# A change to a kernel

A Trainium2 kernel in Tile. Each change is traced through the code before it is run; then its result is given, and at the end why.

## The inputs

From the reference program:

~~~python
D_MODEL = 2048
BATCH = 1
SEQ = 256
DEPTH = 2
HEAD_DIM = 128
MIX_WIDTH = D_MODEL
GDN_HEADS = MIX_WIDTH // (2 * HEAD_DIM)
GDN_WIDTH = GDN_HEADS * HEAD_DIM
LRU_WIDTH = MIX_WIDTH - GDN_WIDTH
LRU_BLOCK = HEAD_DIM
LRU_BLOCKS = LRU_WIDTH // LRU_BLOCK
FOX_HEADS = MIX_WIDTH // (2 * HEAD_DIM)
FOX_WIDTH = FOX_HEADS * HEAD_DIM
MOBA_HEADS = (MIX_WIDTH - FOX_WIDTH) // HEAD_DIM
MOBA_WIDTH = MOBA_HEADS * HEAD_DIM
CONV_WIDTH = 4
GDN_CHUNK = 64
LRU_C = 8.0
FOX_Q_BLOCK = 128
MOBA_BLOCK = 256
MOBA_TOPK = 3
MOBA_Q_CHUNK = 16
ROPE_THETA = 500000.0
ROPE_DIM = HEAD_DIM // 4
D_FF = ((8 * D_MODEL + 3 * 256 - 1) // (3 * 256)) * 256
NORM_EPS = 1e-6
N_EVEN = (DEPTH + 1) // 2
N_ODD = DEPTH // 2
AB_SIZES = (GDN_WIDTH, GDN_WIDTH, GDN_WIDTH, GDN_WIDTH, GDN_HEADS, GDN_HEADS, LRU_WIDTH, LRU_WIDTH)
AB_IN = 4 * GDN_WIDTH + 2 * GDN_HEADS + 2 * LRU_WIDTH
CD_SIZES = (FOX_WIDTH, FOX_WIDTH, FOX_WIDTH, FOX_HEADS, MOBA_WIDTH, MOBA_WIDTH, MOBA_WIDTH)
~~~

The reference program's inputs, by name, type and shape:

~~~text
x: float32 [1, 256, 2048]
ab_norm: float32 [1, 2048]
ab_w_in: float32 [1, 2048, 6160]
ab_conv_qkv: float32 [1, 4, 3072]
ab_a_log: float32 [1, 8]
ab_dt_bias: float32 [1, 8]
ab_out_norm: float32 [1, 128]
ab_lru_conv_w: float32 [1, 4, 1024]
ab_lru_conv_b: float32 [1, 1024]
ab_lru_wa: float32 [1, 8, 128, 128]
ab_lru_ba: float32 [1, 1024]
ab_lru_wx: float32 [1, 8, 128, 128]
ab_lru_bx: float32 [1, 1024]
ab_lru_lambda: float32 [1, 1024]
ab_w_out: float32 [1, 2048, 2048]
cd_norm: float32 [1, 2048]
cd_w_in: float32 [1, 2048, 6152]
cd_f_bias: float32 [1, 8]
cd_w_out: float32 [1, 2048, 2048]
ffn_norm: float32 [2, 2048]
ffn_w_gate: float32 [2, 2048, 5632]
ffn_w_up: float32 [2, 2048, 5632]
ffn_w_down: float32 [2, 5632, 2048]
final_norm: float32 [2048]
~~~

## The kernel

This version passes the check below. Parts that the changes do not touch are left out, as marked.

~~~python
import concourse.bass as bass
from concourse import mybir
from concourse.mybir import dt
F32, F32R, I32 = dt.float32, dt.float32r, dt.int32
AF = mybir.ActivationFunctionType
ALU = mybir.AluOpType
AX = mybir.AxisListType
PSUM = bass.MemoryType.PSUM
D = 2048
T = 256
NK = D // 128
NH = 8
# ... lines 13 to 24 left out
_TABS = [("ident", 128), ("e16", 16), ("e8", 8), ("ones", 128), ("vm", 128), ("u", 128), ("mz", 128), ("mpos", 128),
         ("ml", 32), ("i16", 16), ("half", 2)]
# ... lines 27 to 33 left out
    def tile(self, *a, **k):
        return self.pool.tile(*a, **k)
def body(tc, A, out):
# ... lines 37 to 42 left out
    res = pool("res", 1)
    wr = pool("wr", 3)
    wh = pool("wh", 4)
    wl = pool("wl", 3)
    acc = pool("acc", 4, space=PSUM)
    msp = pool("msp", 4, space=PSUM)
    mx, ogp, fp = Phase(), Phase(), Phase()
    loads, more, big, few = [0], [], ["t2", 4], [5]
    spot = {}
    def phase(mixer):
        st = ExitStack()
        sub = lambda name, bufs: st.enter_context(tc.tile_pool(name=name, bufs=bufs))
        ogp.pool = sub("og" if mixer else "hid", 3 if mixer else 1)
        fp.pool = ogp.pool if mixer else sub("fp", 1)
        mx.pool = sub("mx" if mixer else "fx", 1)
# ... lines 58 to 63 left out
    X = res.tile([128, NK, 2, T], F32R, name="X", tag="X")
# ... lines 65 to 71 left out
    for _ in range(2):
# ... lines 73 to 75 left out
    def rsqrt(y, x, tmp):
# ... lines 77 to 79 left out
        for _ in range(3):
# ... lines 81 to 102 left out
    def start(gen, pace=2):
        if next(gen, tasks) is not tasks:
            tasks.append([count[0], gen, pace])
    def step(t):
        tasks.remove(t)
        if next(t[1], tasks) is not tasks:
            tasks.append([count[0], *t[1:]])
# ... lines 110 to 115 left out
    def need(what):
        while what not in done:
            step(tasks[0])
# ... lines 119 to 129 left out
    def load(src):
# ... lines 131 to 134 left out
            raw = wr.tile([128, 1024], F32, name="raw")
        nc.sync.dma_start(raw, src)
# ... lines 137 to 143 left out
    def unit(src):
        return split(load(src))
    def wstat(src, wide=False, mid=None, spare=False):
        n = 2 if wide else 1
        P = ms([128, n, T], "Pw") if spare else acc.tile([128, n, T], F32, name="Pw", tag="acc")
        for u in range(2):
            hi, lo = (t.rearrange("p (k n) -> p k n", n=128) for t in unit(src[u]))
            for kk in range(8):
                k = 8 * u + kk
                if wide:
                    PE.matmul(P.rearrange("p a b -> p (a b)"), hi[:, kk], X[:, k].rearrange("p a b -> p (a b)"),
                              start=k == 0, stop=False)
                else:
                    PE.matmul(P[:, 0], hi[:, kk], X[:, k, 0], start=k == 0, stop=False)
                    PE.matmul(P[:, 0], hi[:, kk], X[:, k, 1], start=False, stop=False)
                PE.matmul(P[:, 0], lo[:, kk], X[:, k, 0], start=False, stop=k == NK - 1)
# ... lines 160 to 163 left out
    def first(src, n, w):
        m = T + n * 128
        xw = [h.rearrange("p a b -> p (a b)")] + [ogp.tile([128, 4 * D // 2], F32, name=f"xw{i}", tag="og") for i in range(3)]
        xw = [t[:, 0:4 * m].rearrange("p (k n) -> p k n", n=m) for t in xw]
        Ps = [acc.tile([128, T], F32, name="Pw", tag="acc") for _ in range(n)]
        for a, b in [(k, k + 1) for k in range(6)] + [(k, k + 2) for k in range(6, NK, 2)]:
            nc.sync.dma_start(xw[a // 4][:, a % 4:a % 4 + b - a], src[:, a:b])
# ... lines 171 to 173 left out
        for u in range(NK // 2):
            hi = wh.tile([128, 1024], F32R, name="whi")
            lo = wl.tile([128, 1024], F32R, name="wlo")
            for a, b in [(0, 1), (1, 2)] if u < 3 else [(0, 2)]:
                ks = range(2 * u + a, 2 * u + b)
                for k in ks:
                    x = xw[k // 4][:, k % 4, 0:T]
                    S.activation(X[:, k, 0], x, AF.Copy, scale=w[:, k:k + 1])
                    V.scalar_tensor_tensor(out=X[:, k, 1], in0=x, scalar=w[:, k:k + 1], in1=X[:, k, 0].bitcast(F32),
# ... lines 183 to 191 left out
                for k in ks:
                    for i, P in enumerate(Ps):
                        ws = slice((k % 2 * n + i) * 128, (k % 2 * n + i + 1) * 128)
                        PE.matmul(P, hi[:, ws], X[:, k, 0], start=k == 0, stop=False)
                        PE.matmul(P, hi[:, ws], X[:, k, 1], start=False, stop=False)
                        PE.matmul(P, lo[:, ws], X[:, k, 0], start=False, stop=k == NK - 1)
# ... lines 198 to 224 left out
    def xstat(xk, srcs, tail=0):
        Ps = [acc.tile([128, 512], F32, name=f"Px{t}", tag="acc") for t in range(2)]
        n = len(srcs) * 2
        held = []
        for u, src in enumerate(srcs):
            w = [t.rearrange("p (k n) -> p k n", n=512) for t in unit(src)]
            held.append((u, w))
# ... lines 232 to 255 left out
    def to_x(g, w, late=False):
        if late:
            yield
        for kt in range(4 * g, 4 * g + 4):
# ... lines 260 to 264 left out
            S.activation(X[:, kt, 0], P, AF.Copy, scale=w[:, kt:kt + 1])
            V.scalar_tensor_tensor(out=X[:, kt, 1], in0=P, scalar=w[:, kt:kt + 1], in1=X[:, kt, 0].bitcast(F32),
                                   op0=ALU.mult, op1=ALU.subtract)
    def rstd(P=None):
# ... lines 269 to 271 left out
        if P is None:
            V.tensor_reduce(out=x, in_=ssp, axis=AX.X, op=ALU.add)
# ... lines 274 to 287 left out
    def summed(Y, p, last, w):
        def f():
            for t in range(2):
                for c in range(2):
                    hs = h[:, t, (2 * p + c) * 512:(2 * p + c + 1) * 512]
                    V.tensor_tensor(out=hs, in0=Y.F[t, c], in1=hs, op=ALU.add)
            for c in range(2):
                sumsq(2 * p + c)
        def turned(g):
            def f():
                start(to_x(g, w), 1)
                if g == 3:
                    finish()
            return f
        at = [(last.plain[1 + 3 * c], 0) for c in range(2)] if p == 0 else [(Y.plain[-1], 0)] * 2
        return [(Y.plain[-1], 0, f)] + [(*z, turned(2 * p + c)) for c, z in enumerate(at)]
    def norm_then(w):
        def f(g):
            sumsq(g)
            start(to_x(g, w, late=True))
            if g == 3:
                finish()
        return f
    def combine(f, r=None):
        c = (spot["cc4"]() if "cc4" in spot else
             mx.tile([128, 4, 2, 128], F32, name="cc4", **(dict(tag="a", bufs=1) if more else dict(tag="ha", bufs=2))))
# ... lines 314 to 324 left out
    def combine_x(x4, r=None):
        f = (spot["cf"]() if "cf" in spot else
             mx.tile([128, 4, T], F32, name="cf", **(dict(tag="de", bufs=1) if more else dict(tag="hb", bufs=2))))
        V.tensor_tensor(out=f, in0=x4[:, :, 0].bitcast(F32), in1=x4[:, :, 1].bitcast(F32), op=ALU.add)
        return run(combine([f[:, :, t * 128:(t + 1) * 128] for t in range(2)], r))
# ... lines 330 to 333 left out
    class Mix:
        def __init__(self, src, x, comb, nd, pool, tag, first=False):
            self.pool, self.tag, self.comb, self.ns = pool, tag, comb, len(comb)
            self.n = 2 * (nd - self.ns)
            self.F, self.left = {}, {}
            self.src, self.x = src, x
            sevens = [self.seven(m) for m in comb]
            self.early = [y[i] for i in range(4) for y in sevens]
            self.direct = [y[i] for i in range(4, 7) for y in sevens]
            self.plain = [self.simple(i, u, first) for m in range(nd) if m not in comb for u in (2 * m, 2 * m + 1) for i in range(2)]
            self.after = []
        def bank(self, t, i):
            if (t, i) not in self.F:
                self.F[t, i] = self.pool.tile([128, 512], F32, name=f"F{t}{i}", tag=self.tag)
                self.left[t, i] = [0, self.ns, self.ns + self.n + self.ns * (t * i == 0)]
# ... lines 349 to 362 left out
        def simple(self, i, u, first):
# ... lines 364 to 367 left out
            return Step("first" if first else "raw",
                        lambda raw: nc.sync.dma_start(raw, self.src(i, u)), use, unit=(i, use))
        def seven(self, m):
            b = {}
            cx = lambda i: lambda kk: [self.comb[m]()[:, j, i, kk] for j in range(2)]
            q = lambda j, t: lambda kk: self.xs(4 * m + 2 * j + kk, t)
            src = self.src
            def get(name, i, u):
                def f(raw):
                    b[name] = raw
                    nc.sync.dma_start(raw, src(i, u))
                return f
            def first_sum():
                V.tensor_tensor(out=b["b11"], in0=b["b11"], in1=b["b12"], op=ALU.add)
                G.dma_start(b["b12"], src(1, 2 * m + 1), accum_op=ALU.add)
# ... lines 383 to 386 left out
            def third_sum():
                G.dma_start(b["b11"], src(0, 2 * m + 1), accum_op=ALU.add)
            y = [Step("ha", get("b11", 0, 2 * m), lambda w: self.add(0, 0, q(0, 0), w)),
                 Step("hb", get("b12", 1, 2 * m), lambda w: self.add(0, 1, cx(0), w), first_sum),
                 Step("hc", get("b22", 1, 2 * m + 1), lambda w: self.add(1, 1, cx(2), w), second_sum, third_sum),
                 Step(None, None, lambda w: self.add(1, 0, cx(1), w), lambda: b["b12"]),
                 Step(None, None, lambda w: self.add(0, 1, cx(3), w), lambda: b["b22"]),
# ... lines 394 to 398 left out
        def middle(self):
            o = {}
            F = self.F
            def copy():
                o["d"] = spot["de"]() if "de" in spot else mx.tile([128, 2, 512], F32, name="de", tag="de", bufs=1)
# ... lines 404 to 414 left out
            n = self.ns
            return [(self.early[n - 1], 1, copy), (self.early[3 * n - 1], 1, sums), (self.early[3 * n - 1], 2, back),
                    (self.early[4 * n - 1], 1, last)]
    def by_halves(last):
        held = []
        def use(y, i, f):
            def g(w):
                held.append((i, f, w))
                if len(held) == len(last):
                    for t in range(2):
                        for i1, f1, w1 in sorted(held, key=lambda z: z[0]):
                            f1(w1, (t,))
# ... lines 427 to 429 left out
    def held_order(blocks):
        order = []
        for Y in blocks:
            by_halves(Y.plain[-3:])
            d, body = list(Y.direct), list(Y.plain)
            order += Y.early
            while d or body:
                order += d[:2] + body[:1]
                d, body = d[2:], body[1:]
        return order
    def stream(order, puts, guard=None, wide=2, small=0, tight=None):
        at = [0, 0, 0]
        where = {id(y): k for k, y in enumerate(order)}
        g = None
        other = lambda tag, k: spot[tag](k) if tag in spot else fp.tile([128, 1024], F32R, name=tag, tag=tag, bufs=2)
        slots, turn = {}, [0]
        bufs = dict(wr=3, raw=wide, ha=2, hb=2, hc=2)
        def loads_to(n, must=False):
            while at[2] < min(n, len(order)):
                y = order[at[2]]
                if y.tag:
                    extra = y.tag == "raw" and turn[0] % 5 in ((1, 3) if wide == 2 else (1,))
                    tag = y.tag if extra or y.tag in bufs and y.tag != "raw" else "wr"
                    q = slots.setdefault(tag, [])
                    if len(q) == bufs[tag]:
                        k = where[id(q[0])]
# ... lines 456 to 460 left out
                    q.append(y.free)
                    turn[0] += y.tag == "raw"
                    y.raw = (wr.tile([128, 1024], F32, name="raw") if tag == "wr" else
                             spot[tag](at[2]) if tag in spot else
# ... lines 465 to 467 left out
        def ahead(n):
            while at[0] < min(n + 1, len(order)):
                y, k = order[at[0]], at[0]
                loads_to(k + 1, True)
                for z in y.needs:
                    low(where[id(z)])
# ... lines 474 to 481 left out
            while at[1] < min(n, len(order)):
                low(at[1])
        def low(k):
            while at[1] <= k:
                y, j = order[at[1]], at[1]
# ... lines 487 to 492 left out
        for n, y in enumerate(order):
            for f in puts.get(n, []):
# ... lines 495 to 503 left out
        for n in sorted(k for k in puts if k >= len(order)):
            for f in puts[n]:
# ... lines 506 to 508 left out
    def ffn(L, then, fin=None):
        gu, dn = A[f"gu{L}"], A[f"dn{L}"]
        cx, ch, blocks = {}, {}, []
        def turned(Y, hid, j, want):
            o = {}
            def first():
                a = o["a"]
                o["P"] = []
                for t in range(2):
# ... lines 518 to 520 left out
                    o["P"].append((P, hid[:, 4 * j:4 * j + 4, :, t * 128:(t + 1) * 128]))
# ... lines 522 to 538 left out
            return o, [(3, first), (4, second)] + ([(6, part), (8, part), (9, last)] if want else [])
        def values(Y, hid, j, want):
# ... lines 541 to 550 left out
            return [(Y.plain[-1], 0, gate), (Y.plain[-1], 1, product)] + [(Y.plain[-1], *z) for z in later]
        def residual(Y, p):
            def half(i):
                def f():
                    for t in range(2):
                        hs = h[:, t, (2 * p + i) * 512:(2 * p + i + 1) * 512]
                        V.tensor_tensor(out=hs, in0=Y.F[t, i], in1=hs, op=ALU.add)
                return f
            return [(Y.plain[-1], 0, half(0)), (Y.plain[-1], 1, half(1))]
        hid = ogp.tile([128, 16, 2, T], F32R, name="hid", tag="hid")
        b, events = 0, []
        for groups, down in (((0, 2, 2, 2), (2, 2)), ((2, 2, 2, 2), (2, 2)), ((2, 2, 2), (1, 1))):
            piece = len(groups)
            for j in range(piece + 2):
                space = (msp, "ms") if len(blocks) % 2 else (acc, "acc")
                if j < piece:
                    Y = Mix(lambda i, u, b=b: gu[b, u, i], lambda k: X[:, k], {m: lambda m=m: cx[m] for m in range(groups[j])}, 4,
                            *space, first=b == 0)
                    Y.after = values(Y, hid, j, j < max(down))
                    b += 1
                else:
                    p = j - piece
                    Y = Mix(lambda i, u, u0=2 * (b - piece), p=p: dn[2 * p + i, u0 + u], lambda k: hid[:, k],
                            {m: lambda m=m: ch[m] for m in range(down[p])}, piece, *space)
                    Y.after = residual(Y, p)
                blocks.append(Y)
        if fin:
            Y.after = []
            by_halves(Y.plain[-5:])
        order, tail = [], []
        for Y in blocks:
            e = list(Y.early)
            r = -(-len(e) // len(tail)) if tail else 0
            while e or tail:
                order += e[:r] + tail[:1]
                e, tail = e[r:], tail[1:]
            cut = len(Y.plain) - 4 * (Y is not blocks[-1])
            d, body, tail = list(Y.direct), Y.plain[:cut], Y.plain[cut:]
            Y.first = (d + body + tail)[0]
            while d or body:
                order += d[:2] + body[:1]
                d, body = d[2:], body[1:]
            events += (Y.middle() if Y.ns else []) + Y.after
        where = {id(y): k for k, y in enumerate(order)}
        puts = {}
        put = lambda k, *f: puts.setdefault(k, []).extend(f)
        for y, w, f in events:
            put(where[id(y)] + 1 + w, f)
        p0 = [where[id(y)] for y in blocks[0].plain]
        put(p0[5], lambda: cx.update({0: combine_x(X[:, 0:4])}))
        put(p0[8], rstd)
        put(p0[10], lambda: cx.update({1: combine_x(X[:, 4:8])}))
        Z, Y = blocks[-2:]
        q = where[id(Y.first)]
        if fin:
            put(where[id(Z.first)] + 4, lambda: then(None))
            for i in range(4):
                put(q - 5 + i, lambda i=i: then(i, True))
            put(q + 3, lambda: then(0))
            put(q + 5, lambda: then(1))
        else:
            put(q + 2, lambda: then(0), lambda: then(1))
        stream(order, puts, blocks[1].early[0])
        if not fin:
            then(2)
            then(3)
            return
        with tc.manual_schedule(engines={V.engine, S.engine}):
            def add(t, i):
                hs = h[:, t, (2 + i) * 512:(3 + i) * 512]
                V.tensor_tensor(out=hs, in0=Y.F[t, i], in1=hs, op=ALU.add)
            fin(add)
    def small_proj(src, n):
        raw = mx.tile([128, NK, n], F32, name="sraw", tag="t1", bufs=few[0])
        nc.sync.dma_start(raw, src)
        yield
        w = mx.tile([128, NK, 2, n], F32R, name="sw2", tag="t2", bufs=4)
        S.copy(w[:, :, 0], raw)
        V.tensor_sub(w[:, :, 1], raw, w[:, :, 0].bitcast(F32))
        yield
        P = ms([2 * n, 2 * T], "Ps")
        for k in range(NK):
            PE.matmul(P, w[:, k].rearrange("p a b -> p (a b)"), X[:, k].rearrange("p a b -> p (a b)"),
# ... lines 634 to 640 stand in the diff
            for i in range(2):
                PE.matmul(Q[:, t], sp[:, i, t * 128:(t + 1) * 128], e, start=i == 0, stop=i == 1)
        o = mx.tile([128, 2, n], F32, name="so", tag="so", bufs=1)
        for t in range(2):
            V.tensor_scalar_mul(o[:, t], Q[:, t], nrm["rs"][:, t:t + 1])
        return o
    def conv(P, w, bias=None):
        x = mx.tile([128, T], F32, name="cx", tag="cx", bufs=2)
        if len(P.shape) == 3:
            S.copy(x, P[:, 1])
            V.tensor_tensor(out=x, in0=P[:, 0], in1=x, op=ALU.add)
            P = x
        V.tensor_tensor(out=x, in0=P, in1=nrm["rb"], op=ALU.mult)
        c = mx.tile([128, T], F32, name="cv", tag="cv", bufs=4)
        if bias is None:
            S.activation(c, x, AF.Copy, scale=w[:, 3:4])
        else:
            S.activation(c, x, AF.Identity, scale=w[:, 3:4], bias=bias)
        for i in range(1, 4):
            V.scalar_tensor_tensor(out=c[:, i:], in0=x[:, 0:T - i], scalar=w[:, 3 - i:4 - i], in1=c[:, i:],
                                   op0=ALU.mult, op1=ALU.add)
        return c
    def mixer0():
        W = A["w0w"]
        beta = mx.tile([128, 2, NH], F32, name="beta")
        gg = mx.tile([128, 2, NH], F32, name="gg")
        eG = mx.tile([128, 2, 2, NH], F32, name="eG")
        neG = mx.tile([128, NH], F32, name="neG")
        eye = mx.tile([128, 128], F32R, name="eye")
        low = mx.tile([128, 2, 128], F32R, name="low")
        c8 = mx.tile([128, 8], F32, name="c8")
        decs = []
        def gates():
            xs = mx.tile([128, 24], F32, name="xs")
            e = mx.tile([128, 48], F32, name="e")
            y = mx.tile([128, 24], F32, name="y24")
            V.tensor_scalar_mul(xs[:, 16:], cl["lam"], -1.0)
            V.tensor_copy(e[:, 40:], cl["alog"])
            S.copy(eye, tb["ident"])
            for ch in range(2):
                V.tensor_scalar(out=low[:, ch], in0=tb["u"], scalar1=-1.0, scalar2=1e30, op0=ALU.add, op1=ALU.mult)
            ba = yield from small_proj(A["w0s"], 16)
            for t in range(2):
                V.tensor_tensor(out=xs[:, 8 * t:8 * t + 8], in0=ba[:, t, NH:], in1=cl["dtb"], op=ALU.add)
            V.tensor_scalar_mul(e[:, 24:40].rearrange("p (a b) -> p a b", a=2), ba[:, :, 0:NH], -1.0)
            V.scalar_tensor_tensor(out=e[:, 0:24], in0=xs, scalar=-1.0, in1=xs, op0=ALU.mult, op1=ALU.min)
            S.activation(e, e, AF.Exp)
            yield
            b = beta.rearrange("p a b -> p (a b)")
            V.tensor_scalar_add(b, e[:, 24:40], 1.0)
            V.reciprocal(b, b)
            yield from log1p_exp_negabs(y, xs, 24, "sp", e[:, 0:24])
            V.scalar_tensor_tensor(out=y, in0=xs, scalar=0.0, in1=y, op0=ALU.max, op1=ALU.add)
            for t in range(2):
                V.scalar_tensor_tensor(out=gg[:, t], in0=y[:, 8 * t:8 * t + 8], scalar=-1.0, in1=e[:, 40:], op0=ALU.mult, op1=ALU.mult)
            V.tensor_scalar_mul(c8, y[:, 16:], 8.0)
            yield
            yield
            dall = ogp.tile([128, NH * 256 + 32], F32, name="dec", tag="og")
            decs.append(dall[:, 0:NH * 256].rearrange("p (a b c) -> p a b c", a=NH, b=2))
            flat = lambda t: t.rearrange("p a b -> p (a b)")
            vgs = {}
            def rates(hds):
                for hd in hds:
                    vgs[hd] = mx.tile([128, 2, 128], F32, name="vg", tag="t1", bufs=few[0])
                    for ch in range(2):
                        V.tensor_scalar_mul(vgs[hd][:, ch], tb["vm"], gg[:, ch, hd:hd + 1])
            def sums(hds):
                P = ms([128, 2, 2, 128], "Pd")
                for i, hd in enumerate(hds):
                    PE.matmul(flat(P[:, i]), eye, flat(low), start=True, stop=False)
                    for ch in range(2):
                        PE.matmul(P[:, i, ch], vgs[hd][:, ch], tb["u"], start=False, stop=ch == 1)
                S.copy(dall[:, hds[0] * 256:hds[0] * 256 + 512], flat(P.rearrange("p a b c -> p a (b c)")))
            rates((0, 1))
            Pc = ms([128, 2, 16], "Pcum")
            PE.matmul(Pc[:, 0], tb["u"], flat(gg), start=True, stop=True)
            PE.matmul(Pc[:, 1], tb["vm"], flat(gg), start=True, stop=True)
            S.copy(dall[:, NH * 256:], flat(Pc))
            yield
# ... lines 721 to 733 left out
        def lru_tile(n, P, lw):
            R, XI = lsc[0][:, 0], lsc[0][:, 1]
            xc = conv(P, cl["cl"][:, 4 * n:4 * n + 4], cl["clb"][:, n:n + 1])
            for _ in range(3):
# ... lines 738 to 787 left out
        def pair_task(pr):
# ... lines 789 to 793 left out
            for j, hd in enumerate(hds):
                qk = qks[hd]
                for _ in range(1 + j):
# ... lines 797 to 817 left out
            for hh, hd in enumerate(hds, h0):
# ... lines 819 to 832 left out
                if hh == 0:
                    mats[gr] = ogp.tile([128, 3, 8, 128], F32, name="gsc", tag="og")
# ... lines 835 to 846 left out
        def group_task(gr):
# ... lines 848 to 876 left out
            for i in range(2):
                V.tensor_scalar_mul(Xi[:, :, 16 * i:16 * i + 16], Xs, tb["half"][:, i:i + 1])
# ... lines 879 to 887 left out
            S.activation(V1, P1, AF.Copy, scale=tb["half"][:, 1:2])
# ... lines 889 to 898 left out
            pairs = [(slice(b0, b0 + 32), slice(b0 + 32, b0 + 64)) for b0 in (0, 64)]
            for a, b in pairs:
                for m in range(8):
                    PE.matmul(P1[b, m], C[a, m, b], Xi[a, m], start=True, stop=True)
            for _, b in pairs:
# ... lines 904 to 906 left out
            for a, b in pairs:
                for m in range(8):
                    PE.matmul(P2[a, m], V1[b, m], Px[b, m, b], start=True, stop=True)
            for a, b in pairs:
# ... lines 911 to 913 left out
            for ch in range(2):
# ... lines 915 to 962 left out
                outs.append(o)
# ... lines 964 to 984 left out
            if gr == 0:
                mats["O"] = ogp.tile([128, 8, 2, T], F32R, name="Od", tag="og")
# ... lines 987 to 993 left out
                V.scalar_tensor_tensor(out=d[:, :, 1], in0=PT, scalar=cl["on"][:, 0:1], in1=d[:, :, 0].bitcast(F32),
                                       op0=ALU.mult, op1=ALU.subtract)
            done.add(f"group{gr}")
        def zproj(zg):
            Ps = xstat(lambda k: X[:, k], [A["w0x"][zg, u] for u in range(8)])
# ... lines 999 to 1002 left out
        waiting, qks, vals = [], {}, {}
        def convs(n):
            for hd, which, P in [waiting.pop(0) for _ in waiting[:n]]:
# ... lines 1006 to 1015 left out
        order = [(2 * p + i, which) for p in range(4) for i, which in ((0, 0), (0, 1), (1, 0), (1, 1), (0, 2), (1, 2))]
        tile_of = lambda hd, which: W[16 + 3 * hd + which]
        Ps, sq = first(A["xw"], 4, cl["n0"])
        waiting += [(*o, P) for o, P in zip(order, Ps)]
        start(squares(sq), 1)
        for n, o in enumerate(order[4:]):
            waiting.append((*o, wstat(tile_of(*o), True, mid=ready if n == 1 else None, spare=n < 3)))
# ... lines 1023 to 1036 left out
        lsc.append(ogp.tile([128, 2, 8, T], F32, name="lsc", tag="og"))
# ... lines 1038 to 1042 left out
        Ol = ogp.tile([128, 8, 2, T], F32R, name="Ol", tag="og")
# ... lines 1044 to 1049 left out
                    tc.keep_in_program_order(S.activation(us[i], us[i], AF.Gelu_apprx_tanh))
                for i in (n, n + 1):
                    V.tensor_tensor(out=us[i], in0=us[i], in1=HS[:, i], op=ALU.mult)
                    S.copy(Ol[:, i, 0], us[i])
                    V.tensor_sub(Ol[:, i, 1], us[i], Ol[:, i, 0].bitcast(F32))
                yield
            done.add("gated")
        start(gated(), 1)
        wo, pre = A["wo0"], []
        for n in range(8):
            if n == 3:
                need("group1")
                soon = mx.tile([128, 4, 1024], F32, name="soon", tag="hst", bufs=1)
                pre += [soon[:, i] for i in range(4)]
            if 3 <= n < 7:
                nc.sync.dma_start(pre[n - 3], wo[(n - 3) % 2, (n - 3) // 2])
            us.append(scaled(wstat(W[8 + n], True), "ly", tag=("cv", "qk0")[n % 2], bufs=4))
        need("group1")
        Od, cx, held = mats["O"], {}, {}
        def place():
            need("gated")
            parts = [ogp.tile([128, 4, 1024], F32, name="held", tag="og"),
                     mx.tile([128, 2, 1024], F32, name="hc", tag="hs", bufs=1)]
            held.update(ha=[parts[0][:, 0], parts[0][:, 1]], hb=[parts[0][:, 2], parts[0][:, 3]],
                        hc=[parts[1][:, 0], parts[1][:, 1]], turn=dict(ha=0, hb=0, hc=0))
            more_hi = mx.tile([128, 4, 1024], F32R, name="thl", tag="hst", bufs=1)
            held.update(thi=[more_hi[:, 0], more_hi[:, 1]], tlo=[more_hi[:, 2], more_hi[:, 3]])
            held["turn"].update(thi=0, tlo=0)
        def next_of(tag):
            def f(_):
                held["turn"][tag] += 1
                return held[tag][held["turn"][tag] % 2]
            return f
        def comb_of(m):
            f = mx.tile([128, 4, T], F32, name="cf", tag="kts", bufs=1)
            c = mx.tile([128, 4, 2, 128], F32, name="cc4", tag="zs", bufs=2)
            spot.update(cf=lambda: f, cc4=lambda: c)
            r = X[:, 8 + 4 * m:12 + 4 * m].rearrange("p a b c -> p (a b c)").rearrange("p (j i k n) -> p j i k n", j=2, i=4, k=2)
            cx[m] = combine_x(Od[:, 4 * m:4 * m + 4], r)
        spot.update({tag: next_of(tag) for tag in ("ha", "hb", "hc", "thi", "tlo")})
        spot["raw"] = lambda _: mx.tile([128, 1024], F32, name="raw", tag="zs", bufs=2)
        spot["de"] = lambda: mx.tile([128, 2, 512], F32, name="de", tag="kts", bufs=1)
        xk = lambda k: Od[:, k] if k < 8 else Ol[:, k - 8]
        blocks = [Mix(lambda c, u, p=p: wo[2 * p + c, u], xk, {m: lambda m=m: cx[m] for m in range(2 * p)}, 4,
                      acc, "acc", first=p == 0) for p in range(2)]
        order = held_order(blocks)
        for y, raw in zip(order, pre):
            y.tag, y.raw = None, raw
        where = {id(y): k for k, y in enumerate(order)}
        puts = {2: [lambda: comb_of(0)], 5: [lambda: comb_of(1)], 7: [place]}
        for p, Y in enumerate(blocks):
            for y, w, f in (Y.middle() if p else []) + summed(Y, p, blocks[1], cl["n1"]):
                puts.setdefault(where[id(y)] + 1 + w, []).append(f)
        stream(order, puts, wide=1, small=10, tight=blocks[0].plain[-1])
        spot.clear()
    def mixer1():
        lf = mx.tile([128, 2, NH], F32, name="lf")
        lw = mx.tile([128, 2, 40], F32, name="lfw")
        nf = mx.tile([40, 3, 128], F32R, name="nf", tag="Sst", bufs=1)
        def forget():
            ff = yield from small_proj(A["w1s"], 8)
            xf = mx.tile([128, 2, NH], F32, name="xf", tag="nl", bufs=1)
            for t in range(2):
                V.tensor_tensor(out=xf[:, t], in0=ff[:, t], in1=cl["fb"], op=ALU.add)
            xff, lff = (t.rearrange("p a b -> p (a b)") for t in (xf, lf))
            yield from log1p_exp_negabs(lff, xff, 16, "ls")
            V.scalar_tensor_tensor(out=lff, in0=xff, scalar=0.0, in1=lff, op0=ALU.min, op1=ALU.subtract)
            yield
            yield
            V.memset(lw, 0.0)
            for c in (0, 32):
                V.tensor_copy(lw[:, :, c:c + 8], lf)
            Pf = ms([40, 2, 128], "Pf")
            PE.matmul(Pf[:, 0], lw[:, 0], tb["u"], start=True, stop=True)
            PE.matmul(Pf[:, 1], lw[:, 0], tb["ones"], start=True, stop=False)
            PE.matmul(Pf[:, 1], lw[:, 1], tb["u"], start=False, stop=True)
            for c, n in ((1, 2), (0, 1)):
                S.copy(nf[:, c:c + n], Pf[:, 0:n])
                V.tensor_tensor(out=nf[32:40, c:c + n], in0=Pf[32:40, 0:n], in1=nf[32:40, c:c + n].bitcast(F32), op=ALU.subtract)
            done.add("forget")
# ... lines 1130 to 1142 stand in the diff
        def attend(i, hd, q, k, O):
            if i == 0:
                sel = mx.tile([40, 128], F32R, name="sel", tag="kt", bufs=2)
                S.copy(sel, tb["e8"][0:40, hd:hd + 1].to_broadcast([40, 128]))
            sc = ms([128, 3, 128], "Psc")
            wide = sc[:, 1:3].rearrange("p a b -> p (a b)")
            if i == 0:
# ... lines 1150 to 1155 stand in the diff
            blocks = (p[:, 0], p[:, 1:3].rearrange("p a b -> p (a b)"))
# ... lines 1157 to 1164 stand in the diff
            yield
# ... lines 1166 to 1171 stand in the diff
            Po = ms([128, T], "PoT")
# ... lines 1173 to 1178 stand in the diff
        def spaced(gen, lag, gap):
            for _ in range(lag):
                yield
            for _ in gen:
# ... lines 1183 to 1199 stand in the diff
                            r, tabs = x[:, :, 0:32], [rope[:, t, j].to_broadcast([128, 4, 32]) for j in range(2)]
                            sw = mx.tile([128, 4, 32], F32, name="sw", tag="t1", bufs=few[0])
                            for c in (0, 16):
# ... lines 1203 to 1208 stand in the diff
                        if t == 0:
                            qk.append(mx.tile([128, 4, 2, 128], F32, name="qk", tag="qk", bufs=2))
                        P = ms([128, 4, 128], "Pq")
                        for j in range(4):
                            PE.transpose(P[:, j], a[t, w][:, j], tb["ident"])
                        S.copy(qk[w][:, :, t], P)
                return f
            def begin():
                if i == half == 0:
                    need("forget")
                if i == 1:
# ... lines 1220 to 1228 stand in the diff
        residual = lambda Y, p: summed(Y, p, blocks[7], cl["n3"])
        parts = ((values, 0), (heads, 0, 0), (heads, 0, 1), (values, 1), (heads, 1, 0), (heads, 1, 1), (residual, 0), (residual, 1))
        for b, (after, *args) in enumerate(parts):
# ... lines 1232 to 1238 stand in the diff
            events += (Y.middle() if Y.ns else []) + after(Y, *args)
# ... lines 1240 to 1250 stand in the diff
        mixer0()
    with phase(False):
        ffn(0, norm_then(cl["n2"]))
    with phase(True):
        mixer1()
    cs = [slice(i * 512, (i + 1) * 512) for i in range(4)]
    fo = []
    def first_half(g, twice=False):
        if g is None:
            fo.append(res.tile([128, 3, D], F32, name="fin", tag="X"))
            nc.sync.dma_start(fo[0][:, 2], A["fw"].to_broadcast([128, D]))
            return
        if twice:
            S.mul(fo[0][:, 2, cs[g]], fo[0][:, 2, cs[g]], 2.0)
            return
        sumsq(g)
        for t in range(2):
            V.tensor_tensor(out=fo[0][:, t, cs[g]], in0=h[:, t, cs[g]], in1=fo[0][:, 2, cs[g]], op=ALU.mult)
        if g == 1:
            V.tensor_reduce(out=part, in_=ssp[:, :, 0:2], axis=AX.X, op=ALU.add)
            V.tensor_scalar(out=part, in0=part, scalar1=1.0 / D, scalar2=EPS, op0=ALU.mult, op1=ALU.add)
            S.activation(pre, part, AF.Sqrt)
    def second_half(add):
        o = fo[0]
        x, y, z = ([f[:, t:t + 1] for t in range(2)] for f in (xf, yf, zf))
        def mean(t, i):
            V.scalar_tensor_tensor(out=(z, x)[i][t], in0=ssp[:, t, 2 + i:3 + i], scalar=1.0 / D,
                                   in1=z[t] if i else part[:, t:t + 1], op0=ALU.mult, op1=ALU.add)
        def root(t):
            S.activation(y[t], ssp[:, t, 3:4], AF.Sqrt, scale=1.0 / D, bias=z[t])
        def rate(t):
            V.reciprocal(z[t], y[t])
            V.scalar_tensor_tensor(out=y[t], in0=x[t], scalar=z[t], in1=y[t], op0=ALU.mult, op1=ALU.add)
            V.reciprocal(y[t], y[t])
        def ready(t, g, eng=nc.sync):
            if g < 2:
                S.activation(o[:, t, cs[g]], o[:, t, cs[g]], AF.Copy, scale=y[t])
            else:
                V.scalar_tensor_tensor(out=o[:, t, cs[g]], in0=h[:, t, cs[g]], scalar=y[t], in1=o[:, 2, cs[g]],
                                       op0=ALU.mult, op1=ALU.mult)
            eng.dma_start(out[:, t, cs[g]], o[:, t, cs[g]])
        for t in range(2):
            add(t, 0)
            sumsq(2, t)
            mean(t, 0)
            add(t, 1)
            sumsq(3, t)
            root(t)
            mean(t, 1)
            rate(t)
            for g in (0, 2, 1, 3):
                ready(t, g, nc.scalar if t == g == 1 else nc.sync)
    part, pre, xf, yf, zf = (res.tile([128, 2], F32, name=f"fin{i}") for i in range(5))
    with phase(False):
        ffn(1, first_half, second_half)
    es.close()
def layout(inputs):
    import numpy as np
    I = {k: np.asarray(v) for k, v in inputs.items()}
    f = np.float32
    ca = np.ascontiguousarray
    def wtiles(w, cols):
        return ca(np.stack([w[:, c:c + 128].reshape(-1, 128, 128).reshape(2, 8, 128, 128).transpose(0, 2, 1, 3).reshape(2, 128, -1)
                            for c in cols]))
    def xgroups(w, cols):
        return ca(np.stack([w[:, c:c + 512].reshape(-1, 2, 128, 512).transpose(0, 2, 1, 3).reshape(-1, 128, 1024)
                            for c in cols]))
    r = {}
    r["x"] = ca(I["x"].reshape(2, 128, D).transpose(1, 0, 2))
    xt = I["x"].reshape(T, NK, 128).transpose(2, 1, 0)
    w0, w1 = I["ab_w_in"][0], I["cd_w_in"][0]
    lx, ly = 4112, 5136
    cols = [lx + 128 * n for n in range(8)] + [ly + 128 * n for n in range(8)]
    for hd in range(8):
        cols += [1024 + 128 * hd, 128 * hd, 2048 + 128 * hd]
    r["w0w"] = wtiles(w0, cols)
    first = [w0[:, c:c + 128].reshape(NK, 128, 128).transpose(1, 0, 2) for c in (cols[16], cols[17], cols[19], cols[20])]
    r["xw"] = ca(np.concatenate([xt, *first], 2))
    r["w0x"] = xgroups(w0, [3072, 3584])
    r["w0s"] = ca(w0[:, 4096:4112].reshape(16, 128, 16).transpose(1, 0, 2))
# ... lines 1331 to 1347 left out
    r["col"] = ca(np.concatenate([parts[n] for n, _ in _COLS], 1))
# ... lines 1349 to 1352 left out
    half = 16
    inv = 500000.0 ** (-np.arange(half) / half)
# ... lines 1355 to 1357 left out
    t = dict(ident=np.eye(128), ones=np.ones((128, 128)), vm=i[:, None] > i[None], u=i[:, None] <= i[None],
             mz=np.zeros((128, 128)), mpos=np.where(i[None] <= i[:, None], 0.0, 1e30),
             ml=ml, i16=i[:, None] % 16 == np.arange(16)[None], half=b16[:, None] % 2 == np.arange(2)[None],
             e16=i[:, None] % 16 == np.arange(16)[None], e8=i[:, None] % 8 == np.arange(8)[None],
             )
    r["tab"] = ca(np.concatenate([np.asarray(t[n], f) for n, _ in _TABS], 1))
# ... lines 1364 to 1377 left out
~~~

## The check

Each version is built for the chip and then run in the instruction-level simulator with its race detector on. The run must end, and the outputs must be finite and agree with the reference within bounds. A version can fail by a data race, a semaphore race, a deadlock, NaN or inf, wrong values, a read of memory that it has not written, or a refusal by the build. The simulator fills memory that was never written with NaN and refuses most reads of bytes that still belong to an earlier tile. Tile gives a tile its slot at its first write; tiles of one tag take their slots in the order in which the code first writes them, while other ready work may be reordered; a deadlock over slots is found when the kernel is built.

## Change 1, to the kernel above

~~~diff
--- before.py
+++ after.py
@@ -634,7 +634,8 @@
                       start=k == 0, stop=k == NK - 1)
         sp = mx.tile([2 * n, 2, T], F32, name="sp", tag=big[0], bufs=big[1])
         S.copy(sp.rearrange("p a b -> p (a b)"), P)
-        yield
+        for _ in range(1 + (n == 8)):
+            yield
         Q = ms([128, 2, n], "Psq")
         e = tb[f"e{n}"][0:2 * n]
         for t in range(2):
@@ -1130,13 +1131,23 @@
         rope = mx.tile([128, 2, 2, 1, 32], F32, name="rope")
         nc.sync.dma_start(rope, A["rope"])
         vv = []
+        cmb = ogp.tile([128, 2, 2, 4, 2, 128], F32R, name="cmb", tag="og", bufs=2)
         Of = ogp.tile([128, 8, 2, T], F32R, name="Of", tag="og", bufs=2)
-        cmb = ogp.tile([128, 2, 2, 4, 2, 128], F32R, name="cmb", tag="og", bufs=2)
         rq = mx.tile([128, 2], F32, name="rq")
         cx, wo = [{}, {}], A["wo1"]
         Om = []
-        def comb_of(m, j=0):
-            cx[j][m] = combine_x((Of if j else X)[:, 4 * m:4 * m + 4], cmb[:, m])
+        def comb_of(m):
+            cx[0][m] = combine_x(X[:, 4 * m:4 * m + 4], cmb[:, m])
+        temps = []
+        def comb_of_heads(m):
+            if not temps:
+                temps.append(ogp.tile([128, 2, 2, 1024], F32, name="temps", tag="og", bufs=2))
+            f, c = (temps[0][:, m, i] for i in range(2))
+            spot.update(cf=lambda: f.rearrange("p (k n) -> p k n", k=4),
+                        cc4=lambda: c.rearrange("p (i k n) -> p i k n", i=4, k=2))
+            r = X[:, 4 * m:4 * m + 4].rearrange("p a b c -> p (a b c)").rearrange("p (j i k n) -> p j i k n", j=2, i=4, k=2)
+            cx[1][m] = combine_x(Of[:, 4 * m:4 * m + 4], r)
+            spot.clear()
         def rates():
             rstd()
             V.tensor_scalar_mul(rq, nrm["rs"], -SCALE)
@@ -1150,6 +1161,7 @@
                 PE.matmul(sc.rearrange("p a b -> p (a b)"), sel, nf.rearrange("p a b -> p (a b)"), start=True, stop=False)
             for dst, qs, ks in ((sc[:, 0], q[:, 0], k[:, 0]), (wide, q[:, 1], k.rearrange("p a b -> p (a b)"))):
                 PE.matmul(dst, qs, ks, start=i == 1, stop=i == 1 or dst is wide)
+            yield
             p = mx.tile([128, 3, 128], F32, name="pr", tag="t2", bufs=4)
             m = mx.tile([128, 2], F32, name="mxx", tag="sm", bufs=12)
             s = mx.tile([128, 2], F32, name="sxx", tag="sm", bufs=12)
@@ -1157,8 +1169,10 @@
             for b, (x, mask) in enumerate(((sc[:, 0], tb["mpos"]), (wide, tab[:, TAB["mz"][0]:TAB["mpos"][1]]))):
                 V.tensor_tensor_reduce(out=blocks[b], in0=x, in1=mask, scale=1.0, scalar=3e38, op0=ALU.add, op1=ALU.min,
                                        accum_out=m[:, b:b + 1])
+            yield
             for b in range(2):
                 S.activation(blocks[b], blocks[b], AF.Exp, scale=-1.0, bias=m[:, b:b + 1], accum_out=s[:, b:b + 1])
+            yield
             V.reciprocal(s, s)
             for b in range(2):
                 S.activation(blocks[b], blocks[b], AF.Copy, scale=s[:, b:b + 1])
@@ -1166,6 +1180,7 @@
             PT = ms([128, 3, 128], "PpT")
             for b in range(3):
                 PE.transpose(PT[:, b], p[:, b], tb["ident"])
+            yield
             pt = mx.tile([128, 3, 128], F32, name="pt", tag="t2", bufs=4)
             S.copy(pt, PT)
             yield
@@ -1173,6 +1188,7 @@
             vs = slice(hd * 128, (hd + 1) * 128)
             PE.matmul(Po, vv[i][:, 0, vs], pt[:, 0:2].rearrange("p a b -> p (a b)"), start=True, stop=False)
             PE.matmul(Po[:, 128:256], vv[i][:, 1, vs], pt[:, 2], start=False, stop=True)
+            yield
             S.copy(O[:, 0], Po)
             V.tensor_tensor(out=O[:, 1], in0=Po, in1=O[:, 0].bitcast(F32), op=ALU.subtract)
             done.add(f"head{i}{hd}")
@@ -1183,17 +1199,20 @@
                 for _ in range(gap):
                     yield
         def values(Y, i):
-            def f():
-                vv.append(ogp.tile([128, 2, 1024], F32, name="vv", tag="half", bufs=2))
-                for t in range(2):
-                    for c in range(2):
+            pairs = (((0, 0), (0, 1)), ((1, 1), (1, 0))) if Y.ns else (((0, 0), (1, 0)), ((0, 1), (1, 1)))
+            def f(j):
+                def g():
+                    if j == 0:
+                        vv.append(ogp.tile([128, 2, 1024], F32, name="vv", tag="half", bufs=2))
+                    for t, c in pairs[j]:
                         S.activation(vv[i][:, t, c * 512:(c + 1) * 512], Y.F[t, c], AF.Copy, scale=nrm["rs"][:, t:t + 1])
-            return [(Y.plain[-1], 0, f)]
+                return g
+            return [(Y.plain[-1], 2 * j, f(j)) for j in range(2)]
         def heads(Y, i, half):
             a, qk = {}, []
-            def scaled_rows():
-                for t in range(2):
-                    for w in range(2):
+            def scaled_rows(t):
+                def f():
+                    for w in (1, 0) if t else (0, 1):
                         x = a[t, w] = mx.tile([128, 4, 128], F32, name="aq", tag="a", bufs=3)
                         S.activation(x.rearrange("p a b -> p (a b)"), Y.F[t, w], AF.Copy, scale=(nrm["rs"] if w else rq)[:, t:t + 1])
                         if i == 1:
@@ -1203,6 +1222,7 @@
                                 V.tensor_tensor(out=sw[:, :, c:c + 16], in0=r[:, :, 16 - c:32 - c], in1=tabs[1][:, :, c:c + 16], op=ALU.mult)
                             V.tensor_tensor(out=r, in0=r, in1=tabs[0], op=ALU.mult)
                             V.tensor_tensor(out=r, in0=r, in1=sw, op=ALU.add)
+                return f
             def turn(t):
                 def f():
                     for w in range(2):
@@ -1220,9 +1240,9 @@
                     Om.append(ogp.tile([128, 4, 2, T], F32R, name="Om", tag="half", bufs=2) if half == 0 else X[:, 12:16])
                 for j in range(4):
                     O = Om[half][:, j] if i else Of[:, 4 * half + j]
-                    lag, gap = (2 * j, 1) if i == half == 1 else (3 * j, 4)
+                    lag, gap = (2 * j, 0) if i == half == 1 else (3 * j, 1)
                     start(spaced(attend(i, 4 * half + j, qk[0][:, j], qk[1][:, j], O), lag, gap), 1)
-            return [(Y.plain[-1], 0, scaled_rows), (Y.plain[-1], 1, turn(0)), (Y.plain[-1], 2, turn(1)), (Y.plain[-1], 3, begin)]
+            return [(Y.plain[-1], w, f) for w, f in ((0, scaled_rows(0)), (2, turn(0)), (2, scaled_rows(1)), (4, turn(1)), (5, begin))]
         few[0] = 2
         big[:] = ["a", 3]
         events, blocks = [], []
@@ -1232,7 +1252,7 @@
             j = int(after is residual)
             src, x = ((lambda c, u, b=b: A["w1x"][2 * b + c, u], lambda k: X[:, k]),
                       (lambda c, u, p=args[0]: wo[2 * p + c, u], lambda k: Of[:, k] if k < 8 else Om[k // 4 - 2][:, k % 4]))[j]
-            Y = Mix(src, x, {m: lambda m=m, j=j: cx[j][m] for m in range(0 if b in (0, 6) else 2)}, 4, acc, "acc", first=b == 0)
+            Y = Mix(src, x, {m: lambda m=m, j=j: cx[j][m] for m in range(2 if b else 0)}, 4, acc, "acc", first=b == 0)
             blocks.append(Y)
         order = held_order(blocks)
         for (after, *args), Y in zip(parts, blocks):
@@ -1240,11 +1260,11 @@
         where = {id(y): k for k, y in enumerate(order)}
         puts = {}
         for y, w, f in [(order[3], 0, rates), (order[4], 0, lambda: start(forget(), 1)), (order[5], 0, lambda: comb_of(0)),
-                        (order[8], 0, lambda: comb_of(1)), (blocks[6].plain[2], 0, lambda: comb_of(0, 1)),
-                        (blocks[6].plain[5], 0, lambda: comb_of(1, 1))] + events:
+                        (order[8], 0, lambda: comb_of(1)), (blocks[5].direct[-1], 0, lambda: comb_of_heads(0)),
+                        (blocks[5].plain[3], 0, lambda: comb_of_heads(1))] + events:
             puts.setdefault(where[id(y)] + 1 + w, []).append(f)
         for u in range(4, 8):
-            puts.setdefault(where[id(blocks[6].plain[2 * u])], []).append(lambda u=u: (need(f"head1{2 * u - 8}"), need(f"head1{2 * u - 7}")))
+            puts.setdefault(where[id(blocks[6].plain[2 * u - 8])], []).append(lambda u=u: (need(f"head1{2 * u - 8}"), need(f"head1{2 * u - 7}")))
         stream(order, puts, blocks[1].early[0], wide=1)
         big[:] = ["t2", 4]
     with phase(True):
~~~

### Trace

Step 1, the hunks in order.
- `small_proj`: one extra yield when n is 8 (`forget`); `sp` and `P` live one tick longer.
- `mixer1` head: `cmb` is declared before `Of`; `comb_of` loses `j`; new `comb_of_heads` makes `temps` (tag "og", bufs 2) and puts its results in X[:, 0:8].
- `attend`: five new yields, which stretch the lives of the "ms" tiles Psc, PpT and PoT and of the "t2" tiles.
- `values`: split in two, at +0 and +2, with a bank order that depends on `Y.ns`.
- `heads`: `scaled_rows(t)` is split, events move to 0, 2, 2, 4, 5, and the gap changes.
- Mix: block 6 gets two combined m (ns 2) where it had none.
- puts: combinations move into block 5; the `need` indices become `2 * u - 8`.

Step 2, `small_proj`. `sp` takes tag "a", bufs 3, since `big[:] = ["a", 3]`. Does it meet the "aq" tiles? `forget` starts after `order[4]`, in block 0 (16 plain steps); "aq" is first written after block 1. A late task would also be finished by `need("forget")`. Values do not change.

Step 3, slots of "og". The first write of `cmb` is at `(order[5], 0, lambda: comb_of(0))`; `Of` is first written by head 0 after block 1. `temps` is the third tile on two slots, so it needs `cmb` or `Of` released. `Of` is read through block 7. Is `cmb` finished in code order? It is read through `cx[0][m]` by blocks 1 to 5. Block 5's `early` holds y0 to y3 of both m and its `direct` y4 to y6. `comb_of_heads(0)` is put at `blocks[5].direct[-1]` plus 1, before the next order entry. All combined steps have been emitted by then, so `temps` can take the slot of `cmb` without a cycle. Bytes per partition: `cmb` 2·2·4·2·128·4 = 16384, `Of` 8·2·256·4 = 16384, `temps` 2·2·1024·4 = 16384; nothing grows.

Step 4, shapes in `comb_of_heads`. `temps[0][:, m, i]` is [128, 1024]; as `cf` it becomes 4 x 256, and as `cc4` 4 x 2 x 128, the shapes of the default tiles. r is X[:, 4m:4m+4], 4·2·256 = 2048, viewed as j2 i4 k2 n128, which matches `cmb[:, m]` = [2, 4, 2, 128]. Indexing `[:, j, i, kk]` gives [128, 128]. `run(combine(...))` picks up `spot` before `spot.clear()`; the body of `combine` is left out, but the lookup of `cc4` is its first printed line and `run` comes before the clear. No other `spot` entry exists in mixer1, because mixer0 clears it at its end.

Step 5, X[:, 0:8] overwritten during block 5. Who still reads it? The plain steps have m in 2 and 3, so u = 4..7, two k each, k = 8..15. The steps of `seven` read `4 * m + 2 * j + kk`, k = 0..7, all no later than `direct[-1]`. `comb_of_heads(0)` writes X[:, 0:4] and `comb_of_heads(1)`, after `plain[3]`, writes X[:, 4:8]. No later order entry wants the old contents, and the write-after-read is a tracked dependency. Head outputs in X[:, 12:16] do not touch this range.

Step 6, are the heads of i = 0 in `Of` by then? The second half begins at block 2's `plain[-1]` + 5. The longest lag is 9 and `attend` has 7 yields (two old, five new) at gap 1, about 16 ticks. Blocks 3 and 4 have 8 + 6 + 8 = 22 entries each, so completion falls well before block 5's last direct step. The task pacing lines are left out, but the old spacing was 9 + 2·4 = 17, nearly the same.

Step 7, is the combination in X destroyed before blocks 6 and 7 finish with it? `summed` for p = 0 starts `to_x(0)` after `last.plain[1]` and `to_x(1)` after `last.plain[4]`, writing X[:, 0:4] and X[:, 4:8] while block 7 runs. Block 7's order after `early` is d0 d1 p0 d2 d3 p1 d4 d5 p2. The four combinations are read as cx(0), cx(2), cx(1) in `early` and cx(3) in y4, which is d0, d1. All precede p1. d4 and d5 are y6, whose line is left out; every one of the four combinations is already accounted for in y1 to y4, and `q` reads Of. The write is therefore later in code than the reads shown.

Step 8, PSUM banks of "acc", four slots. The readers of a block's F[1, *] now come two entries into the next block. The next block's `early` begins y0m0, y0m1, y1m0, y1m1: the first two only write F00. At +0 two banks are read out, at +2 the rest, before y1 writes F01. Bank first-write order for ns 2 is 00, 01, 11, 10, which `values` and `scaled_rows` follow (`(1, 0) if t` gives F11, then F10). Block 0 has ns 0 and goes 00, 10, 01, 11, the other `pairs`. Even strict rotation of slots is satisfied. Block 5 to 6 now also enters with `early`, the same pattern.

Step 9, "aq", bufs 3. Two tiles are written at +0, transposed by `turn(0)` at +2, then two more are written by `scaled_rows(1)`, which the list places after `turn(0)` at the same key. `turn(1)` follows at +4, `begin` at +5. At most two are live, and `qk` is whole before `begin`.

Step 10, `attend` on "ms", four banks. Steps: Psc 0 to 1, PpT 4 to 5, PoT 6 to 7. Heads are 3 ticks apart. At tick 7: first head's PoT, second's PpT, third's Psc, three banks. At tick 10 three again. `Pq` of the next block comes around tick 24 of that block, when at most the last head remains. "t2": p lives 1 to 4, pt 5 to 6; at most two or three of 4. "sm" needs two per head of 12. `sel` is written and read inside one step. For i = half = 1, gap 0 makes `for _ in range(gap)` empty, so a head runs through in one step; that is sequential and harmless.

Step 11, "half", bufs 2. vv[0], vv[1], `Om`: `Om` is first written by head 1·0 after block 4, and vv[0] is last read by head 0·7 in block 3 or so. vv[1] is filled by +2 after block 3.

Step 12, `need` indices. Block 6 now has 8 plain entries, u 4..7 with two i, so u sits at 2(u−4) = 2u−8: 0, 2, 4, 6. Each needs heads 2u−8 and 2u−7, the k 2u and 2u+1 of `Om`. Heads 4 to 7 begin at entry 5 of block 6; `plain[4]` comes later, so their tasks exist and `need` can step them. With the old index 2u = 14 the list would have overrun, so the new one is required and in range.

Step 13, block 6 with ns 2. `events` adds `Y.middle()` from `Y.ns`, its weight source has the same form as block 7's, and cx[1][0], cx[1][1] are set before block 6's y1. Its numerical scheme is the one block 7 already uses.

Step 14, weighing. No step ended in a fault. The riskiest new access is the combination of heads kept in X[:, 0:8] against `to_x` from block 6's `summed`; it is closed by `at = [(last.plain[1 + 3 * c], 0) ...]` standing after d0, d1. Remaining doubt lies in left-out pacing and slot details that could bring a slot deadlock. The forecast is a pass.

Verdict before the run: it passes the check (chance of passing: 85 in 100).

### Result

The version passed the check. It also gave the right result on a Trainium2 chip.

## Why change 1 passed

A near version deadlocked:

~~~text
DeadlockException: Deadlock detected!
Tile fin_18816 (needed by I-18817, InstDMACopy from kernel.py::1271) is waiting for a slot of tag 'X' of pool 'res' (bufs=1); all of that tag's slots are held by X_77.
Tile raw_12907 (needed by I-12908, InstDMACopy from kernel.py::369) is waiting for a slot of tag 'raw' (without tag= or offset=, a tile's tag is its name) of pool 'mx' (bufs=1); all of that tag's slots are held by raw_12740.
Tile F01_12766 (needed by I-12767, InstMatmult from kernel.py::358) is waiting for a slot of tag 'acc' of pool 'acc' (bufs=4); all of that tag's slots are held by F00_12746, F10_12404, F10_12753, F11_12370.
[cut]
~~~

From that version to this one:

~~~diff
--- before.py
+++ after.py
@@ -1132,11 +1132,21 @@
         nc.sync.dma_start(rope, A["rope"])
         vv = []
+        cmb = ogp.tile([128, 2, 2, 4, 2, 128], F32R, name="cmb", tag="og", bufs=2)
         Of = ogp.tile([128, 8, 2, T], F32R, name="Of", tag="og", bufs=2)
-        cmb = ogp.tile([128, 2, 2, 4, 2, 128], F32R, name="cmb", tag="og", bufs=2)
         rq = mx.tile([128, 2], F32, name="rq")
         cx, wo = [{}, {}], A["wo1"]
         Om = []
-        def comb_of(m, j=0):
-            cx[j][m] = combine_x((Of if j else X)[:, 4 * m:4 * m + 4], cmb[:, m])
+        def comb_of(m):
+            cx[0][m] = combine_x(X[:, 4 * m:4 * m + 4], cmb[:, m])
+        temps = []
+        def comb_of_heads(m):
+            if not temps:
+                temps.append(ogp.tile([128, 2, 2, 1024], F32, name="temps", tag="og", bufs=2))
+            f, c = (temps[0][:, m, i] for i in range(2))
+            spot.update(cf=lambda: f.rearrange("p (k n) -> p k n", k=4),
+                        cc4=lambda: c.rearrange("p (i k n) -> p i k n", i=4, k=2))
+            r = X[:, 4 * m:4 * m + 4].rearrange("p a b c -> p (a b c)").rearrange("p (j i k n) -> p j i k n", j=2, i=4, k=2)
+            cx[1][m] = combine_x(Of[:, 4 * m:4 * m + 4], r)
+            spot.clear()
         def rates():
             rstd()
@@ -1243,5 +1253,5 @@
             src, x = ((lambda c, u, b=b: A["w1x"][2 * b + c, u], lambda k: X[:, k]),
                       (lambda c, u, p=args[0]: wo[2 * p + c, u], lambda k: Of[:, k] if k < 8 else Om[k // 4 - 2][:, k % 4]))[j]
-            Y = Mix(src, x, {m: lambda m=m, j=j: cx[j][m] for m in range(0 if b in (0, 6) else 2)}, 4, acc, "acc", first=b == 0)
+            Y = Mix(src, x, {m: lambda m=m, j=j: cx[j][m] for m in range(2 if b else 0)}, 4, acc, "acc", first=b == 0)
             blocks.append(Y)
         order = held_order(blocks)
@@ -1251,9 +1261,9 @@
         puts = {}
         for y, w, f in [(order[3], 0, rates), (order[4], 0, lambda: start(forget(), 1)), (order[5], 0, lambda: comb_of(0)),
-                        (order[8], 0, lambda: comb_of(1)), (blocks[6].plain[2], 0, lambda: comb_of(0, 1)),
-                        (blocks[6].plain[5], 0, lambda: comb_of(1, 1))] + events:
+                        (order[8], 0, lambda: comb_of(1)), (blocks[5].direct[-1], 0, lambda: comb_of_heads(0)),
+                        (blocks[5].plain[3], 0, lambda: comb_of_heads(1))] + events:
             puts.setdefault(where[id(y)] + 1 + w, []).append(f)
         for u in range(4, 8):
-            puts.setdefault(where[id(blocks[6].plain[2 * u])], []).append(lambda u=u: (need(f"head1{2 * u - 8}"), need(f"head1{2 * u - 7}")))
+            puts.setdefault(where[id(blocks[6].plain[2 * u - 8])], []).append(lambda u=u: (need(f"head1{2 * u - 8}"), need(f"head1{2 * u - 7}")))
         stream(order, puts, blocks[1].early[0], wide=1)
         big[:] = ["t2", 4]
~~~

The easiest place to break is the four "acc" banks where block 6 starts. Block 5's last two banks, F11 then F10, are read last by `(2, scaled_rows(1))`, issued before the third entry of block 6.

With `range(2 if b else 0)` block 6 has ns 2 and opens with `early`. Its first two entries are the y0 steps, `self.add(0, 0, ...)`, so they need F00 alone. F01 is first written by y1, the third entry, after those reads.

The near version's `range(0 if b in (0, 6) else 2)` gave block 6 only plain steps. Its first entry took F00 and F10, and its second wanted F01 before `scaled_rows(1)` had been issued. The message names this: `F01_12766` waits while `F00_12746`, `F10_12753`, `F10_12404` and `F11_12370` hold the slots. The last two are likely block 5's; `raw_12907` and `fin_18816` likely wait downstream.

The deciding rule is the code's first-write order over four slots, all of them held in the message, while `tc.manual_schedule` keeps PE and ACT in the order written, so that the readers placed later cannot go first. Before the change every reader in `values` and `heads` sat at +0. `comb_of_heads` and its new places in `puts` let block 6 be combined: the results go to X[:, 0:8], and `cmb` is free for `temps`.

The trace in hindsight. Step 8 decided it: "Block 5 to 6 now also enters with `early`". Two steps hold false statements, 1 and 8. Step 1 says that "`sp` and `P` live one tick longer": only `sp` does, since `S.copy` has read `P` before the added yield. It also says that the new yields in `attend` stretch the "t2" tiles: only `pr` spans more yields, while `pt` still spans one. In step 8, "The readers of a block's F[1, *] now come two entries into the next block" holds for blocks 1 to 5; after block 0 the late pair is F01 and F11, as that step's own later sentence implies, and the finished banks of blocks 6 and 7 are all read at +0, through `summed`.

Step 14 ranks X[:, 0:8] against `to_x` as riskiest; the near run points to the banks of step 8. Steps 4 and 7 lean on left-out lines of `combine` and `seven`, and step 6 on left-out pacing. The pass settles the pacing and slot doubts for this build and simulator run; the chip run gave the right result too.

To carry over. When the readers of a rotating set of PSUM tiles are moved some entries later, count for each following block, combined or plain, which tiles its first entries write before those readers are issued.
